# A change to a kernel

A Trainium2 kernel in raw Bass. Each change is traced through the code before it is run; then its result is given, and at the end why.

## The inputs

From the reference program:

~~~python
D_MODEL = 1024
BATCH = 1
SEQ = 256
DEPTH = 2
GRID_W = 64
CTX_LEN = 256
N_BRANCH = 3
BRANCH_W = 1024
Q_BLOCK = 128
EPS = 1e-6
ROPE_BASE = 10000.0
NEG_INF = -1e30
MLA_HEADS = 8
MLA_NOPE = 64
MLA_ROPE = 32
MLA_V = 128
MLA_Q_RANK = 384
MLA_KV_RANK = 256
DIFF_HEADS = 8
DIFF_HD = 64
DIFF_V = 2 * DIFF_HD
SWA_HEADS = 16
SWA_KV_HEADS = 4
SWA_GROUP = SWA_HEADS // SWA_KV_HEADS
SWA_HD = 64
WINDOW = 128
IN_SPLITS = (MLA_Q_RANK, MLA_KV_RANK, MLA_ROPE,
             DIFF_HEADS * 2 * DIFF_HD, DIFF_HEADS * 2 * DIFF_HD, DIFF_HEADS * DIFF_V,
             SWA_HEADS * SWA_HD, SWA_KV_HEADS * SWA_HD, SWA_KV_HEADS * SWA_HD,
             N_BRANCH * BRANCH_W, N_BRANCH * D_MODEL)
D_IN = sum(IN_SPLITS)
DEPTH_2 = 4
N_MIXERS = 3
CHUNK = 128
A_WIDTH = 2 * D_MODEL
A_GROUPS = 8
A_GROUP_DIM = A_WIDTH // A_GROUPS
HEAD_DIM = 128
B_HEADS = D_MODEL // HEAD_DIM
B_PATTERNS = ((128, 1), (512, 4), (2048, 16))
N_B_GROUPS = len(B_PATTERNS)
B_WIDTH = B_HEADS * HEAD_DIM
def setup_inputs(seed=0):
    out = dict(first_inputs(seed))
    for name, value in second_inputs(seed + 1).items():
        if name != "x":
            out[name + "_2"] = value
    return out
def setup_inputs(seed=0):
    import zlib
    import numpy as np
    out = dict(_drawn_inputs(seed))
    spreads = {}
    factors = {'b_mod': 3.304,
     'norm_g': 3.666,
     'mla_q_norm': 8.0,
     'mla_kv_norm': 8.0,
     'diff_subln': 6.383,
     'swa_sink': 8.0,
     'b_q_gain_2': 5.345,
     'b_k_gain_2': 6.35}
    for name, (base, spread) in spreads.items():
        noise = np.random.default_rng([zlib.crc32(name.encode()), seed]).standard_normal(out[name].shape)
        drawn = base * np.exp(spread * noise) if base else spread * noise
        out[name] = __import__('jax').numpy.asarray(drawn.astype(out[name].dtype))
    for name, factor in factors.items():
        out[name] = (out[name] * factor).astype(out[name].dtype)
    return out
~~~

## The kernel

This version passes the check below. Parts that the changes do not touch are left out, as marked.

~~~python
import math
from contextlib import ExitStack
import concourse.bass as bass
import numpy as np
from concourse import mybir
F32 = mybir.dt.float32
F32R = mybir.dt.float32r
ALU = mybir.AluOpType
ACT = mybir.ActivationFunctionType
AX_X = mybir.AxisListType.X
P = 128
D = 1024
KD = D // P
CTX_TILES = (0, 1)
LAT_TILES = (2, 3)
ALL_TILES = CTX_TILES + LAT_TILES
# ... lines 17 to 20 left out
DH, DHD = 8, 64
# ... lines 22 to 26 left out
NBG = 3
# ... lines 28 to 45 left out
class Signals:
# ... lines 47 to 53 left out
    def up(self, name, key=None):
        self.count[name] = self.count.get(name, 0) + 1
        self.seen[name, key] = (name, self.count[name])
        return self.sem(name), 1
    def same(self, name, key, other):
        self.seen[name, key] = (other, self.count[other])
    def emptying(self, name, key, job):
        self.seen[name, key] = ("emptied", job)
    def at(self, name, key=None):
        if not self.known:
            return self.sem(name), 1
        other, value = self.known[name, key]
        if other == "emptied":
            return self.emptied(value)
        return self.sem(other), value
    def nth(self, name, n):
        return self.sem(name), n
# ... lines 71 to 77 left out
    def emptied(self, key):
        b, n = self.bank(key)
        return self.sem(f"bank{b}_emptied"), n
# ... lines 81 to 89 left out
        self.at = []
        self.rider = None
        self.pfirst = self.plast = None
def plan():
# ... lines 94 to 129 left out
        qt = ALL_TILES if l == 0 else LAT_TILES
# ... lines 131 to 224 left out
    for i in range(4):
# ... lines 226 to 231 left out
        if kind == 0:
# ... lines 233 to 244 left out
            for q in range(2):
                if q and i < 3:
                    steps.append(("turn_h2", i + 1, 0))
                gemm("add", ("x2", i, q), LAT_TILES, ("wide", i), ("a_w_out_2", j), 2048, 512 * q, 512, j=q)
        elif kind == 1:
# ... lines 250 to 269 left out
            for q in range(2):
                if q:
                    steps.append(("turn_h2", i + 1, 0))
                gemm("add", ("x2", i, q), LAT_TILES, ("by",), ("b_w_out_2", j), D, 512 * q, 512, j=q)
        else:
# ... lines 275 to 284 left out
            for q in range(2):
# ... lines 286 to 288 left out
                gemm("add", ("x2", i, q), LAT_TILES, ("wide", i), ("c_w_out_2", j), 2048, 512 * q, 512, j=q)
# ... lines 290 to 292 left out
HEADS = {0: MH, 1: DH, 2: SH}
# ... lines 294 to 299 left out
def key_tiles(t):
    return CTX_TILES if t in CTX_TILES else ALL_TILES
# ... lines 302 to 307 left out
def program(nc, dram, out, known):
    ctx = ExitStack()
    with ctx:
        S = Signals(nc, ctx, known)
# ... lines 312 to 330 left out
        STG = place("stage", [P, 3072])
# ... lines 332 to 372 left out
        QTB = place("b_q_turned", [P, NBG, BH, 256], at=R)
        KTB = place("b_k_turned", [P, NBG, BH, 256], at=R + 24576)
# ... lines 375 to 400 left out
        NLAM = place("neg_lam", [P, 2])
# ... lines 402 to 404 left out
        LS = place("row_sums", [P, 2, 2, 16])
        ES = place("sink_exp", [P, 2, 16])
        RL = place("row_inverse", [P, 2, 2, 16])
        CC = place("map_ratio", [P, 4, 2])
# ... lines 409 to 417 left out
        def stage(n):
            return STG[:, 512 * (n % 4):512 * (n % 4) + 512]
        def probs_at(r, i):
            return stage(i) if r == 1 else STG[:, 512 * ((i + 4) % 6):512 * ((i + 4) % 6) + 512]
        def spare(n):
            return STG[:, 2048 + 512 * (n % 2):2560 + 512 * (n % 2)]
# ... lines 424 to 437 left out
        stage_no = {(u.key, t): n for n, (u, t) in enumerate(staged)}
        before_attention = {steps[n - 1 if steps[n - 1][0] == "gemm" else n - 2][1].key
                            for n, step in enumerate(steps) if step[0] == "b_attend"}
# ... lines 441 to 445 left out
        part_of = {c: n for n, c in enumerate(to_split)}
# ... lines 447 to 480 left out
        def left_ready(left, k):
            if left[0] == "cond":
                return S.at("cond")
            if left[0] == "h" and left[1] < 2:
                return S.at("spare_read", ("turn", "h", left[1], k))
# ... lines 486 to 508 left out
        def items(l, r, qt):
            return [(t, h) for t in qt for h in range(HEADS[r])]
# ... lines 511 to 530 left out
        def _(sp):
# ... lines 532 to 545 left out
            for t in ALL_TILES:
# ... lines 547 to 553 left out
                sp.dma_start(out[0, P * (t - 2):P * (t - 2) + P, :], X[:, t, :]).then_inc(S.sem("stored"), 16)
            sp.wait_ge(S.sem("stored"), 32)
        @block.gpsimd
        def _(pool):
            nc.gpsimd.memset(ONES[:, :], 1.0).then_inc(*S.up("ones"))
            def load(dst, src, name):
# ... lines 560 to 565 stand in the diff
                        pool.wait_ge(*S.emptied((("t", l, 1, j), t)))
                load(WINDOW, dram["k_swa_mask"].rearrange("t p f -> p t f"), "window_landed")
            rows("b_mod", dram["b_mod"].rearrange("l (k p) -> (l k) p", p=P), VEC["b_mod"], 48, 0)
            rows("norm_g", dram["norm_g"].rearrange("l (k p) -> (l k) p", p=P), VEC["norm_g"], 16, 0)
            rows("q_norm", dram["mla_q_norm"].rearrange("l (k p) -> (l k) p", p=P), VEC["q_norm"], 6, 0)
            rows("kv_norm", dram["mla_kv_norm"].rearrange("l (k p) -> (l k) p", p=P), VEC["kv_norm"], 4, 0)
# ... lines 572 to 582 left out
                load(CSB[:, n, :, :], dram["k_rope_b"][n].rearrange("(t p) f -> p t f", p=P), "tables_landed")
            for l in range(2):
                for n, name in enumerate(("diff_lq1", "diff_lk1", "diff_lq2", "diff_lk2")):
                    load(LAMV[:, l, n, :], dram[name][l:l + 1, :].to_broadcast([P, 64]), "small_landed")
                load(SINK[:, l, :], dram["swa_sink"][l:l + 1, :].to_broadcast([P, SH]), "small_landed")
            for t in ALL_TILES:
# ... lines 589 to 594 stand in the diff
            load(ACC[:, :, :].rearrange("p t d -> p (t d)"), acc_spill, "acc_back")
            load_window(0, ALL_TILES)
            for h in (SH - 2, SH - 1):
                pool.wait_ge(*S.filled(("s", 0, 2, ALL_TILES[-1], h, 0)))
            for t in ALL_TILES:
# ... lines 600 to 605 stand in the diff
            for n, name in enumerate(("b_q_gain_2", "b_k_gain_2")):
                for g in range(NBG):
                    load(BGROW[:, n, g, :], dram[name][0, g:g + 1, 0:ROT].to_broadcast([P, ROT]), "b_mask_landed")
            load(FNORM[:, :], dram["final_norm"].unsqueeze(0).to_broadcast([P, D]), "b_mask_landed")
            def load_spatial(j):
                load(WS[:, :, :], dram["a_w_s_2"][j].rearrange("g i j -> i g j"), "spatial_landed")
# ... lines 612 to 628 left out
        def _(pe):
# ... lines 630 to 635 left out
            def take(pool, key):
                b = POOL[pool][turns[pool] % len(POOL[pool])]
                turns[pool] += 1
                if uses[b]:
                    pe.wait_ge(*S.nth(f"bank{b}_emptied", uses[b]))
# ... lines 641 to 645 left out
            def once(event):
                sem, value = event
                if (str(sem), value) not in waited:
                    waited.add((str(sem), value))
# ... lines 650 to 653 left out
            def gemm(u, turned):
# ... lines 655 to 664 left out
                for n, (src, k0, kt, col, width) in enumerate(u.chunks):
# ... lines 666 to 672 left out
                    if u.more.get("tail") and n in (1, 2):
                        l, r, qt = u.more["tail"]
                        done = len(items(l, r, qt))
# ... lines 676 to 682 left out
                    for t in u.tiles:
# ... lines 684 to 695 left out
                        if n == len(u.chunks) - 1:
                            mm.then_inc(*fills(b))
                            if t == u.tiles[-1]:
                                S.same("w_used", c, f"bank{b}_filled")
                        elif t == u.tiles[-1]:
# ... lines 701 to 705 left out
            def ride(u, n, pool="out"):
# ... lines 707 to 722 left out
                if last:
                    mm.then_inc(*fills(b))
                    S.same("w_used", c, f"bank{b}_filled")
# ... lines 726 to 758 left out
            def turn_h(l, half):
                pieces = [(("turn", "h", l, k), [(XN[:, t, P * k:P * k + P], P * t) for t in ALL_TILES], "turn4",
                           [("normed_ctx" if t in CTX_TILES else "normed", (l, t, k // 4)) for t in ALL_TILES])
# ... lines 762 to 775 left out
            def turn_qk(u):
                width, pieces = qk_parts(u)
                for t in u.tiles:
                    once(S.at("staged", (u.key, t)))
                    st = stage(stage_no[u.key, t])
                    turn(("turn", u.key, t), [(st[:, width * n:width * n + width], P * n) for n in range(pieces)],
                         "turn4")
            def qk_ready(l, r, t, h):
# ... lines 784 to 786 left out
                for kt in key_tiles(t):
                    once(S.emptied(("turn", k, kt)))
            def values_ready(l, r, t, h):
                for kt in key_tiles(t):
# ... lines 791 to 793 left out
            def attend(l, r, qt, start=FIRST, stop=None):
                todo = items(l, r, qt)
                width = VALUE[r]
                for i in range(start, stop or len(todo)):
                    if i < len(todo):
                        t, h = todo[i]
                        nk = P * len(key_tiles(t))
                        qk_ready(l, r, t, h)
                        if r == 0:
                            b = take("turn4" if i < FIRST else "wide", ("s", l, r, t, h, 0))
                            pe.matmul(banks[b][:, 0:nk], QT[0:MQ, h, P * t:P * t + P], KTT[0:MQ, h, 0:nk],
                                      start=True, stop=True).then_inc(*fills(b))
                        elif r == 1 or h % 2 == 0:
# ... lines 807 to 809 left out
                            q_high, k_high = QH[:, hq, P * t:P * t + P], KH[:, hk, 0:nk]
                            ql = q_low(l, r, hq, 1, t).rearrange("p a c -> p (a c)")
                            kl = k_low(l, r, hk, 1, slice(0, nk)).rearrange("p a c -> p (a c)")
                            for m, b in enumerate(two):
                                a = slice(64 * m, 64 * m + 64)
                                pe.matmul(banks[b][:, 0:nk], q_high[a], k_high[a], start=True, stop=False)
                            for m, b in enumerate(two):
                                a = slice(64 * m, 64 * m + 64)
                                pe.matmul(banks[b][:, 0:nk], ql[a], k_high[a], start=False, stop=False)
                            for m, b in enumerate(two):
                                a = slice(64 * m, 64 * m + 64)
                                pe.matmul(banks[b][:, 0:nk], q_high[a], kl[a], start=False,
                                          stop=True).then_inc(*fills(b))
                    if LAG <= i < len(todo) + LAG:
                        t, h = todo[i - LAG]
                        pe.wait_ge(*S.at("probs", (l, r, t, h)))
                        pr = probs_at(r, i - LAG)
                        turn(("pt", l, r, t, h), [(pr[:, P * n:P * n + P], P * n) for n in range(len(key_tiles(t)))])
                    if i >= PV_LAG:
# ... lines 829 to 837 left out
                        kts = key_tiles(t)
                        slot = n_item % PT_SLOTS
                        pt = PTS[:, 512 * slot:512 * slot + 512]
                        for n, kt in enumerate(kts):
# ... lines 842 to 844 left out
                        if gn == GROUP[r] - 1:
                            mm.then_inc(*fills(open_bank))
                            S.same("pt_used", (l, r, n_item), f"bank{open_bank}_filled")
# ... lines 848 to 862 left out
            def gates(l, kinds):
                for s in kinds:
                    for j in range(2):
# ... lines 866 to 869 left out
                        pe.matmul(banks[b][:, :], ONES[:, :], stage(n), start=True, stop=True).then_inc(*fills(b))
# ... lines 871 to 906 left out
            def b_scores(i, t, h):
                nk = P * (t - 1)
                pool = "turn4" if i < FIRST else "wide"
                b = take(pool, ("bs", t, h, 0))
                for g in range(NBG):
# ... lines 912 to 914 left out
                    o = banks[b][:, nk * g:nk * g + nk] if not (g == 2 and t == 3) else banks[b][:, 0:nk]
                    mm = pe.matmul(o, QTB[:, g, h, P * (t - 2):P * (t - 2) + P], KTB[:, g, h, 0:nk],
# ... lines 917 to 925 left out
            def b_attend():
# ... lines 927 to 932 left out
                for i in range(FIRST, len(todo) + B_LAG + 1):
# ... lines 934 to 943 left out
                    if i > B_LAG:
# ... lines 945 to 957 left out
                        if h % 4 == 3:
                            mm.then_inc(*fills(open_bank))
                            S.same("b_pt_used", n_item, f"bank{open_bank}_filled")
# ... lines 961 to 995 left out
        def _(act):
            prepared = [0]
            spares = [0]
# ... lines 999 to 1005 left out
            def link(ins):
                ins.then_inc(*S.up("scalar_step"))
                act.wait_ge(*S.nth("scalar_step", S.count["scalar_step"]))
# ... lines 1009 to 1019 left out
            def take_spare():
                n = spares[0]
                spares[0] += 1
                if n >= 2:
                    act.wait_ge(*S.nth("spare_read", n - 1))
                return spare(n)
            def gemm(u, turned):
# ... lines 1027 to 1038 left out
                for n, t in enumerate(u.tiles):
# ... lines 1040 to 1058 left out
            def x_scale(u, t):
                if u.left[0] != "h" or u.left[1] < 2:
                    return {}
                if ("rstd", u.left[1]) not in known_rstd:
                    known_rstd.add(("rstd", u.left[1]))
                    act.wait_ge(*S.at("rstd", u.left[1]))
                return {"scale": RSTD[:, t - 2:t - 1]}
            def take_out(u, t):
                w = u.width
                for key in ((u.key, t),):
# ... lines 1069 to 1081 left out
                    if u.kind in ("add", "branch", "c_g"):
# ... lines 1083 to 1092 left out
                    elif u.kind == "mla_q":
                        st = stage(stage_no[key])
# ... lines 1095 to 1097 left out
                    elif u.kind == "mla_kv":
                        st = stage(stage_no[key])[:, 0:2 * MQ].rearrange("p (h f) -> p h f", h=2)
# ... lines 1100 to 1107 left out
                    elif u.kind == "rope":
                        nc.scalar.copy(stage(stage_no[key]), src[:, :]).then_inc(*S.empties(key))
                        S.emptying("staged", key, key)
                    elif u.kind == "swa_k":
                        st = stage(stage_no[key]).rearrange("p (g d f) -> p g d f", g=4, d=2)
# ... lines 1113 to 1116 left out
                    elif u.kind == "value":
                        j = u.more["j"]
                        nc.scalar.copy(V[:, t, 512 * j:512 * j + w], src[:, 0:w]).then_inc(*S.empties(key))
                    elif u.kind == "z" and u.key[2:] == (0, 0):
                        nc.scalar.activation(ACC[:, t, 0:512], src[:, :],
                                             ACT.Sigmoid).then_inc(*S.up("z_sigmoid", key))
                    elif u.kind in ("z", "a_z"):
                        nc.scalar.activation(take_spare(), src[:, :], ACT.Sigmoid,
                                             **x_scale(u, t)).then_inc(*S.up("spare_written", key))
                    elif u.kind == "gm":
# ... lines 1127 to 1129 left out
                    elif u.kind == "a_v":
# ... lines 1131 to 1133 left out
                        nc.scalar.activation(take_spare(), src[:, :], ACT.Square,
                                             accum_out=STAT[:, 0, 4 * (t - 2) + j:4 * (t - 2) + j + 1], **x_scale(u, t)
                                             ).then_inc(*S.empties(key))
                    elif u.kind == "a_u":
# ... lines 1138 to 1140 left out
                    elif u.kind == "b_qk":
                        n = stage_no[key]
                        st = stage(n)
# ... lines 1144 to 1150 left out
                    elif u.kind == "b_v":
# ... lines 1152 to 1154 left out
                    elif u.kind == "b_z":
# ... lines 1156 to 1158 left out
                    elif u.kind == "c_x":
# ... lines 1160 to 1162 left out
                    elif u.kind == "c_z":
# ... lines 1164 to 1166 left out
            def vectors():
                for n, (dst, rows) in enumerate(((VCOL, NVEC), (VCOL2, NVEC2))):
                    act.wait_ge(*S.filled(("vec", n)))
                    nc.scalar.copy(dst[:, :], ps(("vec", n))[:, 0:rows]).then_inc(*S.empties(("vec", n)))
# ... lines 1171 to 1175 left out
            def small():
                act.wait_ge(*S.at("lam_sums"))
                link(nc.scalar.activation(LAMS[:, :, :], LAMS[:, :, :], ACT.Exp))
                S.same("lam_exp", None, "scalar_step")
# ... lines 1180 to 1207 left out
            def turn_h(l, half):
                for k in range(KD) if half else ():
# ... lines 1210 to 1214 left out
                    dst = take_spare()
                    if k % 2 == 0:
                        act.wait_ge(*S.filled(key))
                        for s in range(2):
                            last = nc.scalar.activation(dst[:, 256 * s:256 * s + 256],
# ... lines 1220 to 1223 left out
                    nc.scalar.activation(HH[:, k, :], dst, ACT.Copy).then_inc(*S.up("turned_high", key))
            def high(key, dst, src, scale=None):
                act.wait_ge(*S.filled(key))
                if scale is None:
                    ins = nc.scalar.activation(dst, src, ACT.Copy)
                else:
                    ins = nc.scalar.activation(dst, src, ACT.Identity, scale=scale)
# ... lines 1231 to 1242 left out
            def mla_norm(l, part, tiles):
                unit, cols, at = C_PART[part]
                load_table(ACT.Sqrt)
                for t in tiles:
# ... lines 1247 to 1249 left out
                    link(last)
                S.same("c_squares", (l, part), "scalar_step")
# ... lines 1252 to 1282 left out
            def attend(l, r, qt, start=FIRST, stop=None):
                todo = items(l, r, qt)
                ring = 4 if r == 1 else 6
                for i in range(start, stop or len(todo) + LAG):
                    if i == len(todo) // 2:
                        prepare(by_key[("z", l, r, 0 if r else 1)].pfirst + PART_SLOTS)
                    if i < len(todo):
                        t, h = todo[i]
                        nk = P * len(key_tiles(t))
                        if i >= ring:
# ... lines 1293 to 1299 stand in the diff
                                                 accum_out=LS[:, t % 2, m, h:h + 1]).then_inc(*S.empties(key))
                        if r != 1:
                            S.emptying("probs", (l, r, t, h), key)
                        if r == 2:
                            nc.scalar.activation(ES[:, t % 2, h:h + 1], SINK[:, l, h:h + 1], ACT.Exp,
                                                 bias=NM[:, i % 8, 0:1]).then_inc(*S.up("sink_exp", (l, t, h)))
                    if i >= LAG and (r == 1 or (i - LAG) % 2):
                        turned(l, r, todo, i - LAG)
            def turned(l, r, todo, n):
                t, h = todo[n]
                key = ("pt", l, r, t, h)
                nk = P * len(key_tiles(t))
# ... lines 1312 to 1314 left out
                slot = n % PT_SLOTS
                nc.scalar.copy(PTS[:, 512 * slot:512 * slot + nk], ps(key)[:, 0:nk]).then_inc(*S.empties(key))
            def head_squares(l, tiles):
                for t in tiles:
                    for g in range(2):
                        act.wait_ge(*S.emptied(("o", l, 1, t, g)))
                    nc.scalar.activation(squares(t), Y[:, t, :].rearrange("p (h f) -> p h f", h=DH),
# ... lines 1322 to 1327 stand in the diff
                prepare(by_key[("z", l, 1, 0)].pfirst + 2 + PART_SLOTS)
            def turn_y(l, r, qt):
                a = P * qt[0]
                for k in range(KD):
                    if k == 4:
                        prepare(by_key[("gm", l, r, 1)].pfirst + 1 + PART_SLOTS)
                    key = ("turn", "y", l, r, k)
# ... lines 1335 to 1382 left out
            def b_attend():
                load_table(ACT.Exp)
                todo = [(t, h) for t in LAT_TILES for h in range(BH)]
                for i in range(len(todo) + B_LAG):
                    if i == 6:
                        prepare(by_key[("x2", 1, 0)].pfirst + PART_SLOTS)
                    if i < len(todo):
                        t, h = todo[i]
                        nk = NBG * P * (t - 1)
                        pr = STG[:, 768 * (i % 4):768 * (i % 4) + nk]
                        act.wait_ge(*S.at("b_neg_max", (t, h)))
                        nc.scalar.activation(pr, pr, ACT.Exp, bias=NM[:, i % 8, 0:1], scale=-1.0,
                                             accum_out=LS[:, t % 2, 0, h:h + 1]).then_inc(*S.up("b_probs", (t, h)))
# ... lines 1396 to 1432 left out
        def _(dve):
            v = nc.vector
            prepared = [0]
            spares = [0]
            by_key = {u.key: u for u in units}
            modulated = set()
            def link(ins):
                ins.then_inc(*S.up("vector_step"))
                dve.wait_ge(*S.nth("vector_step", S.count["vector_step"]))
# ... lines 1442 to 1453 left out
            def low(key, dst, src, hi, scale=None):
                dve.wait_ge(*S.at("turned_high", key))
                if scale is None:
                    ins = v.tensor_tensor(dst, src, hi.bitcast(F32), ALU.subtract)
                else:
                    ins = v.scalar_tensor_tensor(out=dst, in0=src, scalar=scale, in1=hi.bitcast(F32),
                                                 op0=ALU.mult, op1=ALU.subtract)
                ins.then_inc(*S.empties(key))
            def rope(dst, src, n, width, cos, sin, after_last_read=None):
# ... lines 1463 to 1469 left out
                ins = v.tensor_tensor(dst, src, cosb, ALU.mult)
                if after_last_read is None:
                    link(ins)
# ... lines 1473 to 1475 left out
                return v.tensor_tensor(dst, dst, tmp, ALU.add)
            def gemm(u, turned):
# ... lines 1478 to 1484 left out
                for n, t in enumerate(u.tiles):
# ... lines 1486 to 1495 left out
            def take_out(u, t):
                for key in ((u.key, t),):
# ... lines 1498 to 1501 left out
                    if kind == "mla_q" and t in LAT_TILES:
                        st = stage(stage_no[key])[:, 0:4 * MQ].rearrange("p (h f) -> p h f", h=4)[:, :, NOPE:MQ]
                        dve.wait_ge(*S.emptied(key))
                        rope_in_place(st, 4, ROT, CSM[:, 0, t - 2, :], CSM[:, 1, t - 2, :], key)
                    elif kind == "rope" and t in LAT_TILES:
# ... lines 1507 to 1509 left out
                        ins = rope(view(stage(stage_no[key])), view(src[:, :]), 8, 64, CSH[:, 0, t - 2, :],
# ... lines 1511 to 1513 left out
                    elif kind == "swa_k" and t in LAT_TILES:
                        stage_free(dve, key)
                        dve.wait_ge(*S.filled(key))
                        st = stage(stage_no[key]).rearrange("p (g d f) -> p g d f", g=4, d=2)
                        ins = rope(st[:, :, 0, :], src[:, 0:256].rearrange("p (g f) -> p g f", g=4), 4, 64,
                                   CSH[:, 0, t - 2, :], CSH[:, 1, t - 2, :], after_last_read=key)
                        link(ins)
                        v.tensor_copy(st[:, :, 1, :], st[:, :, 0, :]).then_inc(*S.up("staged", key))
                        dve.wait_ge(*S.at("staged", key))
                    elif kind == "z" and u.key[2:] == (0, 0):
# ... lines 1524 to 1526 left out
                    elif kind in ("z", "a_z"):
                        sg = spare(spares[0])
                        spares[0] += 1
                        dve.wait_ge(*S.at("spare_written", key))
                        if kind == "z":
                            ins = v.tensor_tensor(sg, sg, src[:, :], ALU.mult)
                        else:
                            ins = v.scalar_tensor_tensor(out=sg, in0=src[:, :], scalar=RSTD[:, t - 2:t - 1], in1=sg,
# ... lines 1535 to 1543 left out
                        if kind == "z" and u.more["r"] == 1:
                            for q in range(4):
                                f, h = slice(P * q, P * q + P), 8 * t + 4 * j + q
                                ins = v.scalar_tensor_tensor(out=y[:, f], in0=y[:, f], scalar=STAT[:, 2, h:h + 1],
                                                             in1=sg[:, f], op0=ALU.mult, op1=ALU.mult)
                        else:
                            ins = v.tensor_tensor(y, y, sg, ALU.mult)
                        ins.then_inc(*S.up("spare_read", key))
                        S.same(name, k2, "spare_read")
                    elif kind == "branch":
# ... lines 1554 to 1559 left out
                        else:
# ... lines 1561 to 1564 left out
                            link(v.tensor_tensor(ACC[:, t, cols], ACC[:, t, cols], RT[:, :], ALU.add))
                            S.same("acc_summed", (l, r, t, j), "vector_step")
                    elif kind == "update":
# ... lines 1568 to 1576 left out
                        link(v.tensor_tensor(X[:, t, cols], X[:, t, cols], RT[:, :], ALU.add))
                        S.same("x_updated", (l, t, j), "vector_step")
                        if j == 1 and t == u.tiles[-1]:
                            prepare(u.plast + PART_SLOTS + 1)
                    elif kind == "add":
                        dve.wait_ge(*S.filled(key))
                        v.tensor_tensor(X[:, t, cols], X[:, t, cols], src[:, :], ALU.add).then_inc(*S.empties(key))
                        S.emptying("x_updated", (2 + u.key[1], t, j), key)
                    elif kind == "a_v":
                        spares[0] += 1
                        dve.wait_ge(*S.emptied(key))
                        v.memset(CC[:, 0, 0:1], 0.0).then_inc(*S.up("spare_read", key))
                        dve.wait_ge(*S.at("spare_read", key))
                    elif kind == "b_qk":
# ... lines 1591 to 1593 left out
                        st = stage(n)
                        heads = lambda a: a.rearrange("p (h f) -> p h f", h=4)
                        dve.wait_ge(*S.at("b_squares", key))
                        v.tensor_scalar(BST[:, slot, 1, :], BST[:, slot, 0, :], 1.0 / P, EPS, ALU.mult,
                                        ALU.add).then_inc(*S.up("b_variance", key))
                        dve.wait_ge(*S.at("b_deviation", key))
                        link(v.reciprocal(BST[:, slot, 2, :], BST[:, slot, 1, :]))
                        link(v.tensor_scalar(BST[:, slot, 2, :], BST[:, slot, 2, :], RSTD[:, t - 2:t - 1], None,
# ... lines 1602 to 1607 left out
                        link(v.tensor_tensor(rot, rot, BGROW[:, which, g:g + 1, :].to_broadcast([P, 4, ROT]), ALU.mult))
                        rope_in_place(rot, 4, ROT, CSB[:, 0, t - 2, :], CSB[:, 1, t - 2, :], key)
                    elif kind in ("b_z", "c_z"):
# ... lines 1611 to 1614 left out
                    elif kind == "c_g":
# ... lines 1616 to 1620 left out
            def rope_in_place(x, n, width, cos, sin, key):
# ... lines 1622 to 1629 left out
                link(v.tensor_tensor(scaled, x, cos.unsqueeze(1).to_broadcast([P, n, width]), ALU.mult))
                v.tensor_tensor(x, turned, scaled, ALU.add).then_inc(*S.up("staged", key))
# ... lines 1632 to 1639 left out
            def condition():
# ... lines 1641 to 1644 left out
                for half in range(2):
                    ins = v.tensor_tensor(SEL[:, half, :], IDENT[:, 32 * half:32 * half + 2],
                                          IDENT[:, 64 + 32 * half:66 + 32 * half], ALU.add)
# ... lines 1648 to 1651 left out
            def small():
                dve.wait_ge(S.sem("small_landed"), 16 * 10)
                link(v.tensor_tensor(LAMP[:, :, :, :], LAMV[:, :, 0::2, :], LAMV[:, :, 1::2, :], ALU.mult))
                v.tensor_reduce(LAMS[:, :, :], LAMP[:, :, :, :], AX_X, ALU.add).then_inc(*S.up("lam_sums"))
                dve.wait_ge(*S.at("lam_exp"))
                for l in range(2):
                    lam_init = 0.8 - 0.6 * math.exp(-0.3 * l)
                    link(v.tensor_tensor(NLAM[:, l:l + 1], LAMS[:, l, 1:2], LAMS[:, l, 0:1], ALU.subtract))
                    link(v.tensor_scalar(NLAM[:, l:l + 1], NLAM[:, l:l + 1], -lam_init, None, ALU.add))
                    c = VEC["subln"] + l
                    link(v.tensor_scalar(VCOL[:, c:c + 1], VCOL[:, c:c + 1], 1.0 - lam_init, None, ALU.mult))
                link(v.tensor_scalar(NSINK[:, :, :], SINK[:, :, :], -1.0, None, ALU.mult))
                S.same("small_ready", None, "vector_step")
            def modulation(l, j):
# ... lines 1666 to 1670 left out
                v.tensor_tensor(cols, ps(key)[:, 0:8].rearrange("p (f s) -> p f s", s=2), bias,
                                ALU.add).then_inc(*S.empties(key))
                dve.wait_ge(*S.emptied(key))
                modulated.add((l, j))
                if all((l, q) in modulated for q in range(4)) and ("h", l) not in modulated:
                    modulated.add(("h", l))
                    g = VCOL[:, VEC["norm_g"] + KD * l:VEC["norm_g"] + KD * l + KD].unsqueeze(2).to_broadcast([P, KD, 2])
                    v.scalar_tensor_tensor(out=HA[:, l, :, :], in0=MODV[:, l, KD:2 * KD, :], scalar=1.0, in1=g,
                                           op0=ALU.add, op1=ALU.mult).then_inc(*S.up("h_affine", l))
                if (l, j) == (0, 3):
                    prepare(1)
            def deviation(l, tiles):
                a, b = tiles[0], tiles[-1] + 1
                dve.wait_ge(*S.at("squares", l))
                if l in (1, "final"):
                    link(v.tensor_tensor(STAT[:, 0, a:b], STAT[:, 0, a:b], STAT[:, 0, 4 + a:4 + b], ALU.add))
                v.tensor_scalar(STAT[:, 1, a:b], STAT[:, 0, a:b], 1.0 / D, EPS, ALU.mult,
                                ALU.add).then_inc(*S.up("variance", l))
                dve.wait_ge(*S.at("deviation", l))
                link(v.reciprocal(STAT[:, 2, a:b], STAT[:, 1, a:b]))
                S.same("x_inverse", l, "vector_step")
            def norm(l, tiles):
# ... lines 1693 to 1699 left out
                else:
                    if l == 2:
                        ins = v.tensor_tensor(RSTD[:, :], RSTD[:, :], STAT[:, 2, 2:4], ALU.mult)
# ... lines 1703 to 1706 left out
            def turn_h(l, half):
                if half == 0:
                    return
                def affine(k):
                    key = ("turn", "h", l, k)
                    n = spares[0] + k
                    if n >= 2 and k >= 2:
                        dve.wait_ge(*S.at("spare_read", ("turn", "h", l, k - 2)))
                    dve.wait_ge(*S.filled(key))
                    for s in range(2):
                        ins = v.tensor_scalar(spare(n)[:, 256 * s:256 * s + 256], ps(key)[:, 256 * s:256 * s + 256],
                                              HA[:, l, k, s:s + 1], MODV[:, l, k, s:s + 1], ALU.mult, ALU.add)
# ... lines 1719 to 1721 left out
                for k in range(KD):
# ... lines 1723 to 1726 left out
                    v.tensor_tensor(HL[:, k, :], spare(spares[0] + k), HH[:, k, :].bitcast(F32),
                                    ALU.subtract).then_inc(*S.up("spare_read", key))
                    if k % 2 and k + 2 < KD:
                        affine(k + 2)
                spares[0] += KD
            def turn_h2(i, half):
                for k in (4 * half, 4 * half + 2):
                    key = ("turn", "h2", i, k // 2)
                    dve.wait_ge(*S.at("turned_high", key))
                    for q in range(2):
                        col = VEC["gain2"] + KD * i + k + q
                        ins = v.scalar_tensor_tensor(out=HL[:, k + q, 0:256], in0=ps(key)[:, 256 * q:256 * q + 256],
# ... lines 1739 to 1743 left out
            def mla_norm(l, part, tiles):
# ... lines 1745 to 1747 left out
                v.tensor_scalar(STAT[:, 1, a:b], STAT[:, 0, a:b], 1.0 / (cols.stop - cols.start), EPS, ALU.mult,
                                ALU.add).then_inc(*S.up("c_variance", (l, part)))
                dve.wait_ge(*S.at("c_deviation", (l, part)))
                link(v.reciprocal(STAT[:, 2, a:b], STAT[:, 1, a:b]))
# ... lines 1752 to 1760 left out
                for t in LAT_TILES:
                    x = MC[:, t:t + 1, QR + KVR:]
                    link(rope(KR[:, t:t + 1, :], x, 1, ROT, CSM[:, 0, t - 2, :], CSM[:, 1, t - 2, :]))
                S.same("k_rot", l, "vector_step")
# ... lines 1765 to 1775 left out
            def turn_piece(u, n):
# ... lines 1777 to 1801 left out
                for t in u.tiles[n:n + 1]:
                    key = ("turn", u.key, t)
                    dve.wait_ge(*S.filled(key))
                    dst = (QTB if which == 0 else KTB)[:, g, 4 * q:4 * q + 4, P * (t - 2):P * (t - 2) + P]
                    col = VEC2["b_q" if which == 0 else "b_k"] + g
                    v.tensor_scalar(dst, ps(key)[:, :].rearrange("p (n c) -> p n c", n=4), VCOL2[:, col:col + 1],
# ... lines 1808 to 1810 left out
            def attend(l, r, qt, start=FIRST, stop=None):
                todo = items(l, r, qt)
                last_in_group = lambda n: todo[n][1] % GROUP[r] == GROUP[r] - 1
                for i in range(start, stop or len(todo) + PV_LAG + 2):
                    if i == len(todo) // 2 + 2:
                        prepare(by_key[("z", l, r, 0 if r else 1)].pfirst + PART_SLOTS)
                    if i < len(todo):
                        t, h = todo[i]
                        nk = P * len(key_tiles(t))
                        for m in range(MAPS[r]):
# ... lines 1821 to 1823 left out
                            if r == 2:
                                if i == 0:
                                    dve.wait_ge(S.sem("window_landed"), 16 * (l + 1))
                                mx = v.tensor_tensor_reduce(out=s[:, 0:nk], in0=s[:, 0:nk],
                                                            in1=WINDOW[:, 1 if t == 3 else 0, 0:nk], scale=-1.0,
                                                            scalar=NSINK[:, l, h:h + 1], op0=ALU.add, op1=ALU.min,
                                                            accum_out=NM[:, i % 8, 0:1])
                            else:
                                mx = v.tensor_reduce(NM[:, i % 8, m:m + 1], s[:, 0:nk], AX_X, ALU.max, negate=True)
# ... lines 1833 to 1835 left out
                    if r != 1 and LAG <= i < len(todo) + LAG and (i - LAG) % 2 == 0:
# ... lines 1837 to 1839 left out
                        nk = P * len(key_tiles(t))
# ... lines 1841 to 1844 left out
                        v.tensor_copy(PTS[:, 512 * slot:512 * slot + nk], ps(key)[:, 0:nk]).then_inc(*S.empties(key))
                    if i >= PV_LAG + 2 and last_in_group(i - PV_LAG - 2):
                        outputs(l, r, todo[i - PV_LAG - 2][0], todo[i - PV_LAG - 2][1] // GROUP[r])
                if r == 1 and stop == len(todo):
                    combine(l, stop - 1, *todo[stop - 1])
            def combine(l, n, t, h):
                nk = P * len(key_tiles(t))
                c = CC[:, n % 4, :]
# ... lines 1853 to 1865 stand in the diff
                key = ("o", l, r, t, g)
                w = VALUE[r]
                dve.wait_ge(*S.filled(key))
                sums = LS[:, t % 2, 0, hs]
                if r == 2:
                    dve.wait_ge(*S.at("sink_exp", (l, t, n * g + n - 1)))
                    link(v.tensor_tensor(RL[:, t % 2, 1, hs], sums, ES[:, t % 2, hs], ALU.add))
                    sums = RL[:, t % 2, 1, hs]
                link(v.reciprocal(RL[:, t % 2, 0, hs], sums))
                src = ps(key)[:, :].rearrange("p (h f) -> p h f", h=n)
                if (r, g) == (0, 0):
                    for h in range(n):
                        f = slice(w * h, w * h + w)
                        ins = v.scalar_tensor_tensor(out=Y[:, t, f], in0=src[:, h, :], scalar=RL[:, t % 2, 0, h:h + 1],
# ... lines 1880 to 1891 left out
            def head_squares(l, tiles):
                for t in tiles:
                    dve.wait_ge(*S.at("head_squares", (l, t)))
                    link(v.tensor_reduce(STAT[:, 0, 8 * t:8 * t + 8], squares(t), AX_X, ALU.add))
            def head_norm(l, qt):
                a = 8 * qt[0]
                v.tensor_scalar(STAT[:, 1, a:32], STAT[:, 0, a:32], 1.0 / P, EPS, ALU.mult,
                                ALU.add).then_inc(*S.up("head_variance", l))
                dve.wait_ge(*S.at("head_deviation", l))
                link(v.reciprocal(STAT[:, 2, a:32], STAT[:, 1, a:32]))
# ... lines 1902 to 1920 left out
            def gate_diagonals(l, kinds):
                for s in kinds:
                    for j in range(2):
                        st = stage(2 * s + j)
# ... lines 1925 to 1928 left out
            def final_norm():
                deviation("final", LAT_TILES)
                link(v.tensor_copy(RSTD[:, :], STAT[:, 2, 2:4]))
# ... lines 1932 to 1947 left out
            def a_norm(i):
                link(v.tensor_reduce(STAT[:, 2, 0:2], STAT[:, 0, 0:8].rearrange("p (t q) -> p t q", t=2), AX_X, ALU.add))
                v.tensor_scalar(STAT[:, 1, 0:2], STAT[:, 2, 0:2], 1.0 / 2048, EPS, ALU.mult,
                                ALU.add).then_inc(*S.up("a_variance", i))
                dve.wait_ge(*S.at("a_deviation", i))
                link(v.reciprocal(STAT[:, 2, 2:4], STAT[:, 1, 0:2]))
# ... lines 1954 to 1957 left out
            def a_mix(i, j):
                for t in LAT_TILES:
                    for g in range(0, 8, 2):
# ... lines 1961 to 1963 left out
                        for q in range(2):
                            col = VEC2["b_s"] + 8 * j + g + q
                            u = U[:, t - 2, 256 * (g + q):256 * (g + q) + 256]
                            ins = v.scalar_tensor_tensor(out=u, in0=ps(key)[:, 256 * q:256 * q + 256],
                                                         scalar=VCOL2[:, col:col + 1], in1=u, op0=ALU.add, op1=ALU.mult)
                        ins.then_inc(*S.empties(key))
                        dve.wait_ge(*S.emptied(key))
            def turn_wide(i, q):
                for h in range(2):
                    k = 4 * q + 2 * h
                    key = ("turn", "wide", i, k // 2)
                    if i == 2:
                        dve.wait_ge(*S.at("turned_high", key))
                        for n in range(2):
                            col = VEC2["c_scale"] + k + n
                            ins = v.scalar_tensor_tensor(out=WIDEL[:, k + n, :], in0=ps(key)[:, 256 * n:256 * n + 256],
# ... lines 1980 to 1985 left out
            def b_maximum(i, t, h):
                nk = P * (t - 1)
                pr = STG[:, 768 * (i % 4):768 * (i % 4) + NBG * nk]
                split = NBG if t == 2 else 2
                mask = BMASK[:, :, P:256] if t == 2 else BMASK[:, :, :]
                for part, (a, b) in enumerate(((0, split), (split, NBG))):
# ... lines 1992 to 1995 left out
                    ins = v.tensor_tensor_reduce(out=pr[:, nk * a:nk * b].rearrange("p (g k) -> p g k", g=b - a),
                                                 in0=ps(key)[:, 0:nk * (b - a)].rearrange("p (g k) -> p g k", g=b - a),
                                                 in1=mask[:, a:b, :], scale=-1.0,
                                                 scalar=NM[:, i % 8, 1:2] if part else -NEG, op0=ALU.add, op1=ALU.min,
# ... lines 2000 to 2006 left out
            def b_attend():
                todo = [(t, h) for t in LAT_TILES for h in range(BH)]
                for i in range(FIRST, len(todo) + B_LAG + 3):
# ... lines 2010 to 2017 left out
                    if i >= B_LAG + 3 and todo[i - B_LAG - 3][1] % 4 == 3:
# ... lines 2019 to 2022 left out
                        link(v.reciprocal(RL[:, t % 2, 0, hs], LS[:, t % 2, 0, hs]))
# ... lines 2024 to 2055 left out
def shape_constants():
# ... lines 2057 to 2073 left out
    for g, w in enumerate(POOLS):
# ... lines 2075 to 2092 left out
def kernel(**inputs):
# ... lines 2094 to 2096 left out
    arrays.update({f"in_{name}_dram": a for name, a in shape_constants().items()})
    def built(known):
        nc = _bacc.Bacc("TRN2", target_bir_lowering=False, num_devices=1)
        dram = {name[3:-5]: nc.dram_tensor(name, a.shape, F32, kind="ExternalInput").ap() for name, a in arrays.items()}
# ... lines 2101 to 2106 left out
~~~

## The check

Each version is built for the chip and then run in the instruction-level simulator with its race detector on. The run must end, and the outputs must be finite and agree with the reference within bounds. A version can fail by a data race, a semaphore race, a deadlock, NaN or inf, wrong values, a read of memory that it has not written, or a refusal by the build. The simulator fills memory that was never written with NaN and refuses most reads of bytes that still belong to an earlier tile. The race detector takes semaphore waits and drains, with what follows from them, as order. Queue order serves between TensorE's matmuls and transposes, except in the row-tile case below; on another engine it does not order a compute instruction's write after an earlier compute instruction's read, whatever the distance. It also counts as data races, when nothing orders them, two engines on one PSUM bank and 32-partition quadrant, reads included; two matmuls from different row tiles of one tiling mode into one bank and quadrant; and two Pool instructions in which different Q7 cores both read or both write the same 16 partitions, the cores being counted from each operand's start partition. A wait on an engine's compute instruction covers its earlier compute instructions. Most reads of SBUF or PSUM bytes last written under another tensor's name are refused, padding included.

## Change 1, to the kernel above

~~~diff
--- before.py
+++ after.py
@@ -560,6 +560,16 @@
                 pool.dma_start(dst, src).then_inc(S.sem(name), 16)
             def rows(name, src, at, count, which):
                 load(ROWS[at:at + count, which, :], src, "rows_landed")
+            def mix_maps(l, qt):
+                for n, (t, h) in enumerate(items(l, 1, qt)):
+                    nk = P * len(key_tiles(t))
+                    p0, p1 = stage(n)[:, 0:nk], spare(n)[:, 0:nk]
+                    pool.wait_ge(*S.emptied(("s", l, 1, t, h, 0)))
+                    nc.gpsimd.tensor_scalar(CC[:, n % 4, 1:2], LS[:, t % 2, 0, h:h + 1], NLAM[:, l:l + 1], None,
+                                            ALU.mult).then_inc(*S.up("map_weight", (l, t, h)))
+                    pool.wait_ge(*S.at("map_scaled", (l, t, h)))
+                    nc.gpsimd.tensor_tensor(p0, p0, p1, ALU.add).then_inc(*S.up("maps_mixed", (l, t, h)))
+                    S.same("probs", (l, 1, t, h), "maps_mixed")
             def load_window(l, qt):
                 for t in qt:
                     for j in range(2):
@@ -589,6 +599,7 @@
                 for j in range(2):
                     pool.wait_ge(*S.emptied((("t", 0, 0, j), t)))
             load(acc_spill, ACC[:, :, :].rearrange("p t d -> p (t d)"), "acc_saved")
+            mix_maps(0, ALL_TILES)
             for m in range(2):
                 pool.wait_ge(*S.filled(("s", 0, 1, ALL_TILES[-1], DH - 1, m)))
             pool.wait_ge(S.sem("acc_saved"), 16)
@@ -600,6 +611,7 @@
                 x = dram["ctx"] if t in CTX_TILES else dram["x"]
                 load(X[:, t, :], x[0, P * (t % 2):P * (t % 2) + P, :], f"x{t}_back")
             load_window(1, LAT_TILES)
+            mix_maps(1, LAT_TILES)
             for h in (SH - 2, SH - 1):
                 pool.wait_ge(*S.filled(("s", 1, 2, LAT_TILES[-1], h, 0)))
             load(BMASK[:, :, :], dram["k_b_mask"].rearrange("g p f -> p g f"), "b_mask_landed")
@@ -1293,7 +1305,11 @@
                             act.wait_ge(*S.filled(("pt", l, r, *todo[i - ring])))
                         for m in range(MAPS[r]):
                             key = ("s", l, r, t, h, m)
-                            dst = probs_at(r, i) if m == 0 else take_spare()
+                            dst = probs_at(r, i) if m == 0 else spare(i)
+                            if m and i < 2:
+                                act.wait_ge(*S.nth("spare_read", spares[0]))
+                            elif m:
+                                act.wait_ge(*S.at("maps_mixed", (l, *todo[i - 2])))
                             act.wait_ge(*S.at("neg_max", key))
                             nc.scalar.activation(dst[:, 0:nk], ps(key)[:, 0:nk], ACT.Exp, bias=NM[:, i % 8, m:m + 1],
                                                  scale=-1.0 if r == 2 else 1.0,
@@ -1322,6 +1338,7 @@
                                          ACT.Square).then_inc(*S.up("head_squares", (l, t)))
             def head_norm(l, qt):
                 load_table(ACT.Sqrt)
+                act.wait_ge(*S.at("maps_mixed", (l, qt[-1], DH - 1)))
                 act.wait_ge(*S.at("head_variance", l))
                 nc.scalar.activation(STAT[:, 1, 8 * qt[0]:32], STAT[:, 1, 8 * qt[0]:32],
                                      ACT.Sqrt).then_inc(*S.up("head_deviation", l))
@@ -1853,13 +1870,9 @@
                 dve.wait_ge(*S.emptied(("s", l, 1, t, h, 1)))
                 dve.wait_ge(*S.emptied(("s", l, 1, t, h, 0)))
                 link(v.reciprocal(c[:, 0:1], LS[:, t % 2, 1, h:h + 1]))
-                link(v.scalar_tensor_tensor(out=c[:, 1:2], in0=LS[:, t % 2, 0, h:h + 1],
-                                            scalar=NLAM[:, l:l + 1], in1=c[:, 0:1], op0=ALU.mult, op1=ALU.mult))
-                p0 = stage(n)[:, 0:nk]
-                v.scalar_tensor_tensor(out=p0, in0=spare(spares[0])[:, 0:nk], scalar=c[:, 1:2], in1=p0,
-                                       op0=ALU.mult, op1=ALU.add).then_inc(*S.up("spare_read", ("p1", l, t, h)))
-                S.same("probs", (l, 1, t, h), "spare_read")
-                spares[0] += 1
+                dve.wait_ge(*S.at("map_weight", (l, t, h)))
+                p1 = spare(n)[:, 0:nk]
+                v.tensor_scalar(p1, p1, c[:, 0:1], c[:, 1:2], ALU.mult, ALU.mult).then_inc(*S.up("map_scaled", (l, t, h)))
             def outputs(l, r, t, g):
                 n = GROUP[r]
                 hs = slice(n * g, n * g + n)
~~~

### Trace

1. Hunks in order.
 - Pool gains `mix_maps(l, qt)`. It touches `CC`, `LS`, `NLAM`, `stage(n)`, `spare(n)`, and semaphores `map_weight`, `map_scaled`, `maps_mixed`; `probs` for r = 1 now points at `maps_mixed`.
 - Pool calls `mix_maps(0, ALL_TILES)` after the `acc_spill` store.
 - Pool calls `mix_maps(1, LAT_TILES)` after `load_window(1, LAT_TILES)`.
 - ACT's m = 1 map goes to `spare(i)` rather than `take_spare()`, with new waits.
 - ACT's `head_norm` gains a wait on the last `maps_mixed`.
 - DVE's `combine` drops the weight product and the mixing add, waits on `map_weight`, scales `p1` in place and increments `map_scaled`; `spares[0]` and `spare_read` no longer advance there.

2. Operand legality. `CC`, `LS`, `NLAM`, `STG` all come from `place`, and none is a PSUM bank; the Pool operands are `[P, 1]` or `[P, nk]` slices of them. The PSUM page of the Trainium skill bars GpSimd from PSUM, and no `ps(key)` appears in `mix_maps`. Both Pool instructions cover the full 128 partitions from partition 0, so each Q7 core keeps its own 16. The scalar `NLAM[:, l:l+1]` is a per-partition operand like the `scalar=NLAM[...]` of the removed line. Nothing is refused here on the printed lines.

3. One item by hand, layer 0, n = 0, (t, h) = (0, 0), nk = 256. ACT writes `stage(0)` and `LS[:, 0, 0, 0:1]` and increments emptied for m = 0, then `spare(0)` and `LS[:, 0, 1, 0:1]` with emptied for m = 1. Pool waits the first, writes `CC[:, 0, 1:2]`, increments `map_weight`. DVE waits both emptied events, links the reciprocal into `CC[:, 0, 0:1]`, waits `map_weight`, scales `spare(0)`, increments `map_scaled`. Pool waits that, adds into `stage(0)`, increments `maps_mixed`. PE's `pe.wait_ge(*S.at("probs", ...))` sees that event. Every value read is ordered. `NLAM` is covered if `small()` precedes the scores on DVE: ACT's exp waits on `neg_max` from DVE, which covers DVE's earlier instructions. The call site of `small()` is left out.

4. Does reuse of `CC` race? At n = 4 Pool rewrites `CC[:, 0, 1:2]`; by then it has waited `map_scaled` of n = 3, which covers DVE's read at n = 0. DVE rewrites `CC[:, 0, 0:1]` at n = 4 after waiting `map_weight` for n = 3, and Pool issued that only after `map_scaled` of n = 2. So DVE's own earlier read at n = 0 is finished through a wait rather than by queue order.

5. Reuse of `spare` and `LS`. At i = 2 ACT waits `maps_mixed` of item 0 before writing `spare(2)`, the bytes of `spare(0)`. At i = 17 it waits that of item 15. At i = 0 and 1 it waits `spare_read` up to `spares[0]`, the number of spares ACT has taken, and each earlier use has one `spare_read`. Layer 0 at item 16 has t = 2, h = 0 and rewrites `LS[:, 0, 0, 0:1]`; the m = 1 wait at item 15 was on `maps_mixed` of item 13, which covers Pool's and DVE's reads for item 0. No race results.

6. Does the spare count still agree? ACT no longer calls `take_spare()` in attention, and DVE no longer adds to `spares[0]` or `spare_read` in `combine`. Both fall by the same number, so `nth("spare_read", n - 1)` stays matched. The next `take_spare()` on ACT does not count Pool's reads of the spare slots, but the new `maps_mixed` wait in `head_norm` on `(qt[-1], DH - 1)` precedes the z gates of r = 1, so those reads are covered.

7. Where on Pool's queue does `mix_maps(0)` stand? Before it come waits on `(("t", 0, 0, j), t)`, the r = 0 output gemm, and the `acc_spill` store. After it comes `pool.wait_ge(*S.filled(("s", 0, 1, ALL_TILES[-1], DH - 1, m)))`, the last r = 1 score of layer 0, then `load_window(0, ALL_TILES)`. `load_window` opens with `pool.wait_ge(*S.emptied((("t", l, 1, j), t)))`, the output gemm of branch r = 1, so for layer 0 the mixing precedes that wait. Items 0 to 31 can proceed on this ordering, as nothing printed before it depends on an r = 1 probability.

8. The same question for layer 1. The printed order is:
 `load_window(1, LAT_TILES)`
 `mix_maps(1, LAT_TILES)`
 The first call runs, with l = 1, t = 2 and j = 0, `pool.wait_ge(*S.emptied((("t", 1, 1, 0), 2)))`. Four such waits, t in (2, 3) and j in (0, 1), all precede the first instruction of `mix_maps(1)`. They sit on the Pool queue, which the PSUM page calls strict FIFO, so nothing behind them can be issued around them.

9. Can `("t", 1, 1, 0)` for tile 2 be emptied without `mix_maps(1)`? The key holds layer 1 and branch 1: the same `("t", l, r, j)` form guards the r = 0 wait of layer 0 in step 7, and `load_window` uses 1 because the window comes after r = 1. That gemm takes the turned output of branch 1 (`turn_y(l, r, qt)`), which comes from `outputs(l, 1, t, g)`, which waits on the filled `("o", 1, 1, t, g)`. PE fills that from `PTS`, which needs the transposes `("pt", 1, 1, t, h)`, and before these PE waits `S.at("probs", (1, 1, t, h))`. After the change that name means `maps_mixed`, incremented only by Pool inside `mix_maps(1)`.

10. First stop in layer 1. ACT writes item 0, (t, h) = (2, 0), nk = 512, and item 1. DVE enters `combine(1, 0, 2, 0)`, does the reciprocal and waits `map_weight` for (1, 2, 0). Pool has not incremented it, because it stands at the wait of step 8. ACT at item 2, m = 1, waits `maps_mixed` of item 0; PE cannot pass its `probs` wait for item 0. DVE, which would empty the `("t", 1, 1, j)` banks, is held as well. Pool waits for PE and DVE; both wait for Pool. The cycle is closed.

11. Might a wait be met earlier by another count? `emptied(key)` returns `bank{b}_emptied` with n, the use number of that bank for exactly this unit, and the unit comes after the attention of its branch. The count is reached only when that use is emptied, so no earlier increment satisfies it. No schedule breaks the cycle, since each engine's order is the order in which the code issues.

12. Weighing. Steps 3 to 6 close for data order; layer 0 runs. In layer 1 the Pool queue puts the wait on the branch 1 output before the work that output needs. This is certain on every schedule and precedes any output, so nothing wrong-valued is reached first. The forecast is that the run stops in layer 1's r = 1 attention with Pool, DVE, ACT and PE waiting on each other.

Verdict before the run: it deadlocks (chance of passing: 3 in 100).

### Result

The version deadlocked.

~~~text
DeadlockException: Deadlock detected!
simulate(): machine quiescent with 53 timeline(s) still parked — deadlock:
  core 0 I-1511: parked on SemWait { wait: SyncWait { sync_type: semaphore, id: 125, ant_name: Some("bank0_emptied"), wait_mode: sem_ge_imm, wait_value: Some(106), wait_reg: None }, receive_overhead_ns: 8 }
  core 0 I-18576: parked on SemWait { wait: SyncWait { sync_type: semaphore, id: 120, ant_name: Some("bank0_filled"), wait_mode: sem_ge_imm, wait_value: Some(96), wait_reg: None }, receive_overhead_ns: 8 }
  core 0 I-23175: parked on SemWait { wait: SyncWait { sync_type: semaphore, id: 136, ant_name: Some("map_weight"), wait_mode: sem_ge_imm, wait_value: Some(33), wait_reg: None }, receive_overhead_ns: 7 }
[cut]
~~~

## Trying a fix

Steps 8 to 10 found this fault: the parked `bank0_emptied` wait for 106 is likely Pool's in `load_window(1, LAT_TILES)`, and `map_weight` 33 is layer 1's first item after layer 0's 32. The message is cut. `mix_maps(1, LAT_TILES)` must precede that wait.

~~~diff
--- before.py
+++ after.py
@@ -611,6 +611,6 @@
                 x = dram["ctx"] if t in CTX_TILES else dram["x"]
                 load(X[:, t, :], x[0, P * (t % 2):P * (t % 2) + P, :], f"x{t}_back")
+            mix_maps(1, LAT_TILES)
             load_window(1, LAT_TILES)
-            mix_maps(1, LAT_TILES)
             for h in (SH - 2, SH - 1):
                 pool.wait_ge(*S.filled(("s", 1, 2, LAT_TILES[-1], h, 0)))
~~~

Pool now mixes layer 1 before waiting for the output gemm that needs the mixing, as layer 0 already does. The window load keeps its own waits and its count of 32. The mixing needs only scores, `small()` values and `map_scaled`. What remains is a race hidden so far, most likely at the reuse of spare slots around the left-out gates; steps 4 to 6 argue against one. Chance of passing: 85 in 100.

The patched version passed the check.

The pass confirms that the order on Pool's queue was the fault and shows no race behind it in the simulator; the patched version was not run on a chip. The patch cures the cycle and keeps the whole change. It adds no wait, and the window load already had to follow the output of branch 1. "The mixing needs only scores" is not exact: it reads ACT's exponentials and row sums. Giving the parked bank wait to Pool was a guess, marked likely; the gates rest on left-out lines.

## Why change 1 failed

The rule comes from the code, with the Trainium skill's PSUM page: the GpSimd queue is strict FIFO, so a wait holds all work behind it. In the starting kernel DVE did the mixing and raised `probs` itself, so Pool could stand at the window's wait harmlessly. A chip would hang as well, since the cycle lies in the issued program; not run there.

The trace in hindsight. The forecast was right. Steps 8 to 10 decided it: the Pool wait on the branch 1 output ahead of `mix_maps(1, LAT_TILES)`, and the chain from that output back to `maps_mixed`.

Step 9 infers from names that the `("t", 1, 1, j)` unit follows branch 1's attention; `plan` and the body of `outputs` are partly left out. Step 10's place for `combine` in the DVE loop and step 6's order of `head_norm` before the z gates also rest on left-out lines. Step 10's place for ACT, at the `maps_mixed` wait of item 2, is not shown either: ACT first waits `neg_max` of item 2 for m = 0, which DVE, held in `combine`, may not have raised, and the printed part of the message shows no wait on `maps_mixed`. The cycle does not need that wait. The pass of the patched version supports, in the simulator, the data orders closed in steps 3 to 6.

To carry over. When work that produces an event moves onto another engine's in-order queue, check each wait already ahead of it there, in every layer's call order, for one that depends on that event.
